# A change to a kernel

A Trainium2 kernel in raw Bass. Each change is traced through the code before it is run; then its result is given, and at the end why.

## The inputs

From the reference program:

~~~python
D_MODEL = 2048
BATCH = 1
SEQ = 256
DEPTH = 1
MIX_WIDTH = D_MODEL
ATTN_WIDTH = MIX_WIDTH // 2
CONV_WIDTH = MIX_WIDTH - ATTN_WIDTH
N_HEADS = 8
HEAD_DIM = ATTN_WIDTH // N_HEADS
QK_DIM = HEAD_DIM // 2
CONV_K = 3
D_FF = ((8 * D_MODEL + 3 * 256 - 1) // (3 * 256)) * 256
N_BUCKETS = 32
MAX_DISTANCE = 128
Q_BLOCK = 128
NORM_EPS = 1e-6
SUBLN_EPS = 1e-5
IN_COLS = 3 * ATTN_WIDTH + 3 * CONV_WIDTH
N_META = 16
HEAD_DIM_2 = 64
RWKV_HEADS = 16
RWKV_WIDTH = RWKV_HEADS * HEAD_DIM_2
FOX_HEADS = 16
FOX_WIDTH = FOX_HEADS * HEAD_DIM_2
DECAY_LORA = 96
AAA_LORA = 96
GATE_LORA = 256
D_FF_2 = -(-8 * D_MODEL // (3 * 256)) * 256
RMS_EPS = 1e-6
GN_EPS = 64e-5
ATTN_SCALE = HEAD_DIM_2 ** -0.5
RWKV_SPLITS = (RWKV_WIDTH, 2 * RWKV_WIDTH, 3 * RWKV_WIDTH,
               3 * RWKV_WIDTH + DECAY_LORA, 3 * RWKV_WIDTH + DECAY_LORA + AAA_LORA)
RWKV_COLS = 3 * RWKV_WIDTH + DECAY_LORA + AAA_LORA + GATE_LORA
FOX_SPLITS = (FOX_WIDTH, 2 * FOX_WIDTH, 3 * FOX_WIDTH)
def setup_inputs(seed=0):
    out = dict(first_inputs(seed))
    for name, value in second_inputs(seed + 1).items():
        if name != "x":
            out[name + "_2"] = value
    return out
def setup_inputs(seed=0):
    import zlib
    import numpy as np
    out = dict(_drawn_inputs(seed))
    spreads = {}
    factors = {'lambda_q1': 3.548,
     'lambda_q2': 56.63,
     'norm1_g_2': 2.999,
     'rwkv_w2_2': 8.0,
     'rwkv_a0_2': 7.363,
     'rwkv_k_k_2': 64.0,
     'rwkv_k_a_2': 5.288,
     'rwkv_gn_w_2': 30.381,
     'rwkv_gn_b_2': 64.0,
     'fox_q_norm_g_2': 8.0,
     'fox_k_norm_g_2': 8.0,
     'norm2_g_2': 8.0}
    for name, (base, spread) in spreads.items():
        noise = np.random.default_rng([zlib.crc32(name.encode()), seed]).standard_normal(out[name].shape)
        drawn = base * np.exp(spread * noise) if base else spread * noise
        out[name] = __import__('jax').numpy.asarray(drawn.astype(out[name].dtype))
    for name, factor in factors.items():
        out[name] = (out[name] * factor).astype(out[name].dtype)
    return out
~~~

## The kernel

This version passes the check below. Parts that the changes do not touch are left out, as marked.

~~~python
import itertools
import math
from contextlib import ExitStack
import numpy as np
import concourse.bass as bass
from concourse import mybir
P = 128
D = 2048
SEQ = 256
META = 16
TOK = META + SEQ
KT = D // P
# ... lines 13 to 29 left out
SIDE_BANK = 6
# ... lines 31 to 33 left out
MASKED = -1e30
# ... lines 35 to 43 left out
def constants():
    p = np.arange(P)
    parts = {}
# ... lines 47 to 84 left out
    parts["line_mask"] = np.tile(np.where(dist >= 0, 0.0, MASKED), (P, 1))
# ... lines 86 to 96 left out
    def did(self, step):
        self.next += 1
        assert self.steps[step] == self.next, (step, self.steps[step], self.next)
        return self.sem, 1
    def after(self, step):
        return self.sem, self.steps[step]
class Linear:
    def __init__(self, iters, units, first_unit, first_tile, tiles_per_iter):
        self.iters, self.units = iters, units
        self.u0, self.t0, self.tiles = first_unit, first_tile, tiles_per_iter
# ... lines 107 to 111 left out
def transformer_pair_kernel(nc, a, out, table_at):
    ctx = ExitStack()
    with ctx:
        sb = lambda name, shape, dt=F32: ctx.enter_context(nc.sbuf_tensor(name, shape, dt))
        sem = lambda name: ctx.enter_context(nc.semaphore(name))
# ... lines 117 to 126 left out
        rstd = sb("rstd", [P, TOK])
        inv = sb("inv", [P, TOK])
# ... lines 129 to 138 left out
        psum = ctx.enter_context(nc.psum_tensor("psum", [P, 8, 512], F32))
# ... lines 140 to 156 left out
        X = slice(META, TOK)
        def cols(w, kt0, col, step, width=UNIT_C):
            v = w.rearrange("(k p) n -> p k n", p=P)
            def src(i):
                c = bass.ds(col + step * i, width) if step else slice(col, col + width)
# ... lines 162 to 166 left out
        def rows(w, col):
            v = w.rearrange("(i k p) n -> p i k n", p=P, k=UNIT_K)
            def src(i):
                return v[:, bass.ds(i, 1), :, col:col + UNIT_C].rearrange("p i k n -> p (i k) n")
# ... lines 171 to 178 left out
        plan = [
            ("w_in", 6, [cols(w_in, k, 0, UNIT_C) for k in full], 4),
            ("conv", 24, tiles_of(w_in, CONV_BLOCKS), 1),
# ... lines 182 to 185 left out
            ("rkv", 6, [cols(w_in2, k, 0, UNIT_C) for k in full], 4),
            ("lora", 1, [cols(w_in2, k, 3072, 0, 448) for k in full], 4),
            ("fox", 24, tiles_of(w_in2, [FOX0 + P * n for n in range(24)]), 1),
            ("gates", 32, tiles_of(w_in2, [GATE0 + P * n for n in range(32)]), 1),
# ... lines 190 to 194 left out
        L, u, t, d, n_side = {}, 0, 0, 0, 0
# ... lines 196 to 207 left out
        L["rkv"].unrolled = 6
        L["lora"].extra = [cols(w_in2, k, GATE0 - LANES, 0, 64) for k in full]
        L["lora"].width = UNIT_C
# ... lines 211 to 216 left out
        acc_free = sem("acc_free")
# ... lines 218 to 227 left out
        def wait(eng, s, value):
            if not isinstance(value, int) or value > 0:
                eng.wait_ge(s, value)
        def stream_sp(lin):
            n = len(lin.units)
            def body(i):
                for s, src in enumerate(lin.units):
                    u = lin.u0 + n * i + s
# ... lines 236 to 247 left out
        def unit_hi(lin, i, s, halves=range(2)):
            n, wd = len(lin.units), lin.width
            u = lin.u0 + n * i + s
            nc.scalar.wait_ge(raw_ready[s % RAW], 16 * (lin.u0 // RAW + (n // RAW) * i + s // RAW + 1))
# ... lines 252 to 258 left out
        def unit_lo(lin, i, s, halves=range(2)):
            n, wd = len(lin.units), lin.width
            u = lin.u0 + n * i + s
# ... lines 262 to 267 left out
        def products(dst, w1, w0, k, tok, first, last, wide=False):
            pe, n = nc.tensor, tok.stop - tok.start
            if wide:
                both_parts = act[:, :, k, tok]
                pe.matmul(dst.rearrange("p (h n) -> p h n", h=2), w1, both_parts, start=first, stop=False,
# ... lines 273 to 275 left out
            pe.matmul(dst, w1, act_hi[:, k, tok], start=first, stop=False, skip_group_check=True)
            pe.matmul(dst, w1, act_lo[:, k, tok], start=False, stop=False, skip_group_check=True)
            return pe.matmul(dst, w0, act_hi[:, k, tok], start=False, stop=last, skip_group_check=True)
        def unit_mm(lin, i, s, tiles, k0, tok, start, stop, first_of_bank=None, back=3, bank_wait={},
                    by_k=None, mid={}):
            pe = nc.tensor
            u = lin.u0 + len(lin.units) * i + s
            def begin(m, place):
                if start and place is not None and place >= 0:
                    wait(pe, acc_free, lin.t0 + lin.tiles * i + place - back)
                    if m in bank_wait:
                        pe.wait_ge(*bank_wait[m])
            if by_k is not None:
                for k in range(UNIT_K):
# ... lines 290 to 292 left out
                    for m, (dst, c, wd, place) in enumerate(tiles):
# ... lines 294 to 296 left out
                        mm = products(dst, w1, w0, k0 + k, tok, start and k == 0,
                                      stop and k == UNIT_K - 1, lin in wide)
# ... lines 299 to 305 left out
            for m, (dst, c, wd, place) in enumerate(tiles):
# ... lines 307 to 309 left out
                for k in range(UNIT_K):
                    w1, w0 = w_hi[:, s % 2, k, c:c + wd], w_lo[:, s % 2, k, c:c + wd]
                    first = start and k == 0 and (first_of_bank is None or first_of_bank[m])
                    mm = products(dst, w1, w0, k0 + k, tok, first, stop and k == UNIT_K - 1, lin in wide)
# ... lines 314 to 317 left out
        def wait_tile(lin, i, g, m):
            if m == 3:
                size = len(lin.units) * 4 // max(lin.tiles, 4)
                nc.vector.wait_ge(unit_used, lin.u0 + len(lin.units) * i + size * (g + 1))
# ... lines 322 to 326 left out
        def run_hooks(hooks, i, s):
            if isinstance(i, int):
                for f in list(hooks.get((i, s), ())) + list(hooks.get(s, ()) if i == 0 else ()):
                    f()
        def stream_act(lin, hooks={}, after_unit={}, made=0):
            def body(i):
                for s in range(len(lin.units)):
                    run_hooks(hooks, i, s)
                    if not isinstance(i, int) or i > 0 or s >= made:
# ... lines 336 to 340 left out
        def stream_dve(lin, evac, hooks={}, made=0, ahead=None, apart=()):
            n, groups = len(lin.units), lin.tiles // 4
            size = n // groups
            def body(i):
                for s in range(n):
                    run_hooks(hooks, i, s)
                    if not isinstance(i, int) or (i > 0 or s >= made) and (i, s) not in apart:
                        unit_lo(lin, i, s)
                    if s % size == 0:
# ... lines 350 to 352 left out
                        elif not isinstance(i, int) or i > 0:
                            evac(i - 1, groups - 1)
                run_hooks(hooks, i, n)
            repeat(nc.vector, lin.iters, body, lin.unrolled)
            if ahead:
                ahead()
            evac(lin.iters - 1, groups - 1)
        def stream_pe(lin, tok, hooks={}, widths=(P,) * 4, ks=None, made=0, bank_wait={}, by_k=None,
# ... lines 361 to 368 stand in the diff
                        continue
                    g, k = divmod(s, size)
                    c = np.cumsum((0,) + widths)
                    bank = first_bank(lin, i, g)
                    tiles = [(psum[0:widths[m], bank + m, 0:ntok], int(c[m]), widths[m], 4 * g + m)
                             for m in range(4)]
                    if lin.extra:
                        tiles = [(psum[0:96, 4, 0:ntok], UNIT_C - 96, 96, -1)] + tiles
                    k0 = ks[s] if ks else UNIT_K * k
                    apart = lin in by_turns or bank and lin is L["w_in"]
                    unit_mm(lin, i, s, tiles, k0, tok, k == 0, k == size - 1, back=7 if apart else 3,
                            mid=mid.get((i, s) if isinstance(i, int) else None, {}),
                            bank_wait=bank_wait.get((i, s) if isinstance(i, int) else None, {}),
                            by_k=by_k if isinstance(i, int) and i == 0 and g == 0 else None)
# ... lines 383 to 388 stand in the diff
                return 4
            if lin not in by_turns:
                return 0
            return 4 * (1 - (g if lin.tiles == 8 else i % 2))
# ... lines 393 to 397 left out
        def side_sp(*lins):
            for lin in lins:
                for u in range(lin.u0, lin.u1):
                    nc.sync.wait_ge(lo_ready, 2 * (u - RAW + 1))
                    nc.sync.dma_start(side_view(w_raw, u % RAW, 0, KT), lin.units[0](u - lin.u0)) \
                        .then_inc(raw_ready[u % RAW], 16)
        def side_count(lin, u):
            return lin.s0 + u - lin.u0
# ... lines 406 to 409 left out
        def side_hi(first, lin, u, n):
            if n == 0:
                nc.scalar.wait_ge(raw_ready[u % RAW], 16 * (u // RAW + 1))
            if n == 3 or u < first + 2:
# ... lines 414 to 423 left out
        def side_mm(lin, u, q, tok):
            pe, t = nc.tensor, u - lin.u0
            if q == 0:
                pe.wait_ge(acc_free, lin.t0 + t - 1)
            if q % 2 == 0:
                pe.wait_ge(*quarter_ready(side_lo_ready, lo_ready, lin, u, q // 2))
            hi, lo = side_view(w_hi, u % 2, 0, KT), side_view(w_lo, u % 2, 0, KT)
            dst = psum[:, SIDE_BANK + t % 2, 0:tok.stop - tok.start]
            for k in (2 * q, 2 * q + 1):
                pe.matmul(dst, hi[:, k], act_hi[:, k, tok], start=k == 0, stop=False,
                          skip_group_check=True)
                pe.matmul(dst, hi[:, k], act_lo[:, k, tok], start=False, stop=False,
                          skip_group_check=True)
                mm = pe.matmul(dst, lo[:, k], act_hi[:, k, tok], start=False, stop=k == KT - 1,
                               skip_group_check=True)
            if q == 7:
                mm.then_inc(unit_used, 1)
# ... lines 441 to 450 stand in the diff
            u, q = (u + 1, 3) if q == 0 else (u + 2, q - 1)
            return units[u] + (q,) if u < len(units) else None
        def side_units(lins):
            return [(lin, u) for lin in lins for u in range(lin.u0, lin.u1)]
        def side_act(*lins):
            units = side_units(lins)
            for n in range(7):
                side_hi(lins[0].u0, *units[n // 4], n % 4)
                if n == 3:
                    yield
            for n in range(4 * len(units)):
                nxt = side_next(units, n)
                if nxt:
                    side_hi(lins[0].u0, *nxt)
                yield
                yield
        def side_dve(*parts):
            units = side_units([lin for lin, evac in parts])
            evacs = {lin.u0: evac for lin, evac in parts}
# ... lines 470 to 473 left out
            for n in range(4 * len(units)):
                lin, u = units[n // 4]
                if n % 4 == 0 and n:
                    nc.vector.wait_ge(unit_used, u)
                    lin, u = units[n // 4 - 1]
                    evacs[lin.u0](u - lin.u0)
# ... lines 480 to 486 left out
            evacs[lin.u0](u - lin.u0)
        def beside(side):
            def go(n=None):
                while n != 0 and next(side, "end") != "end":
                    n = n and n - 1
            return go
        def ready_beside(side):
            next(side)
            return beside(side)
# ... lines 496 to 502 left out
        def down_act(lin, act_base):
            def body(i, slot):
                if isinstance(i, int) and i == 0:
                    nc.scalar.wait_ge(unit_used, lin.u0 - 3)
                    nc.scalar.wait_ge(hid_done, hid_ready(lin)[1] - L["ffn"].iters + 1)
                else:
                    nc.scalar.wait_ge(unit_used, lin.u0 + 4 * (i - 1))
                    nc.scalar.wait_ge(*hid_ready(lin))
                nc.scalar.activation(act_hi[:, 4 * slot:4 * slot + 4, X], hid[:, bass.ds(4 * i, 4), :],
# ... lines 512 to 515 left out
        def down_lo(lin, act_base, i, slot):
            nc.vector.wait_ge(act_hi_ready, act_base + i + 1)
            nc.vector.tensor_tensor(act_lo[:, 4 * slot:4 * slot + 4, X],
                                    hid[:, bass.ds(4 * i, 4), :],
# ... lines 520 to 524 left out
        def down_dve(lin, act_base, last=lambda s: None):
            def body(i, slot):
                if not isinstance(i, int) or i > 0:
                    down_lo(lin, act_base, i, slot)
                for s in range(1, 4):
                    unit_lo(lin, i, s)
                    if isinstance(i, int) and i == lin.iters - 1:
# ... lines 532 to 535 left out
        def down_pe(lin, lo_base, before_last=lambda s: None):
            def body(i, slot):
                nc.tensor.wait_ge(act_lo_ready, lo_base + i + 1)
                first = isinstance(i, int) and i == 0
                last = isinstance(i, int) and i == lin.iters - 1
                for s in range(4):
                    if first and s < 2:
                        nc.tensor.wait_ge(acc_free, lin.t0 - 2 + 2 * s)
# ... lines 544 to 546 left out
                    unit_mm(lin, i, s, tiles, 4 * slot, X, first, last, [True, False] * 2)
# ... lines 548 to 554 left out
        def hid_ready(lin):
            return hid_done, (L["ffn"].iters if lin is L["down"] else 2 * L["ffn"].iters)
        def take_tiles(lin, i, g, dst, op1=None):
            for m in range(4):
                wait_tile(lin, i, g, m)
                nc.vector.tensor_tensor(dst(m), psum[:, first_bank(lin, i, g) + m, 0:SEQ], rstd[:, X],
                                        ALU.mult).then_inc(acc_free, 1)
        scaled = sem("scaled")
        def add_halves(lin, i, g, dst):
            for m in range(4):
                wait_tile(lin, i, g, m)
                nc.vector.tensor_reduce(dst(m), psum[:, first_bank(lin, i, g) + m]
                                        .rearrange("p (h n) -> p n h", h=2), AX, ALU.add) \
                    .then_inc(acc_free, 1)
        def ffn_evac(lin, q):
            n = lin.iters * q
            by_token = rstd[:, X].unsqueeze(1).broadcast_to([P, 4, SEQ])
            def evac(i, g):
                part = up_n if g else gate_n
                add_halves(lin, i, g, lambda m: part[:, m])
                nc.vector.wait_ge(acc_free, lin.t0 + 8 * i + 4 * g + 4)
                nc.vector.tensor_tensor(part, part, by_token, ALU.mult) \
                    .then_inc(scaled, 1)
                if g == 1:
                    nc.vector.wait_ge(silu_done, n + i + 1)
                    nc.vector.wait_ge(scaled, 2 * (n + i + 1))
                    nc.vector.tensor_tensor(hid[:, bass.ds(4 * i, 4), :], gate_s, up_n, ALU.mult) \
# ... lines 582 to 592 left out
        sum_sq = sb("sum_sq", [P, TOK])
        def norm_inv(name, tok, bank=4):
            n = tok.stop - tok.start
            def f():
                nc.vector.wait_ge(mean_done, NORM[name] + 1)
                nc.vector.tensor_scalar(inv[:, tok], psum[:, bank, 0:n], 1.0 / D, RMS_EPS,
                                        ALU.mult, ALU.add).then_inc(var_done, 1)
                nc.vector.wait_ge(var_done, NORM[name] + 1)
                nc.vector.reciprocal(inv[:, tok], inv[:, tok]).then_inc(inv_done, 1)
            return f
        def norm_rstd(name, tok):
            def f():
                nc.scalar.wait_ge(inv_done, NORM[name] + 1)
                nc.scalar.activation(rstd[:, tok], inv[:, tok], ACT.Sqrt).then_inc(rstd_done, 1)
            return f
        ACT_BASE, LO_BASE, at, at_lo = {}, {}, 0, 0
        for n in ("w_in", "w_out", "ffn", "down", "rkv", "branch", "w_o", "ffn2", "down2"):
# ... lines 610 to 613 left out
        def parts_free(name, k):
            if name in PREV:
                nc.scalar.wait_ge(unit_used, L[PREV[name]].u1 - 3 + k // 4)
            elif name == "rkv":
                nc.scalar.wait_ge(unit_used, L["down"].u1)
            elif name == "branch":
                last = side_count(L["gates"], L["gates"].u1 - 1)
                if k < 12:
                    nc.scalar.wait_ge(side_used, 3 * last + k // 4 + 1)
                else:
                    nc.scalar.wait_ge(unit_used, L["gates"].u1)
        def part_hi(name, src, k, tok, gain=None):
            if k % 4 == 0:
                parts_free(name, k)
            nc.scalar.activation(act_hi[:, k, tok], src, ACT.Copy,
                                 scale=1.0 if gain is None else gain).then_inc(act_hi_ready, 1)
        def part_lo(name, src, k, tok, gain=None):
            nc.vector.wait_ge(act_hi_ready, ACT_BASE[name] + k + 1)
            hi = act_hi[:, k, tok].bitcast(F32)
            if gain is None:
# ... lines 634 to 659 left out
        class GroupNorm:
            def __init__(self, nth, tok, squares=None, parts=None, bank=4):
                self.nth, self.tok, self.bank = nth, tok, bank
                self.squares, self.parts = (SQ, n_part) if squares is None else (squares, parts)
# ... lines 664 to 666 left out
            def group_part(self, g):
# ... lines 668 to 672 left out
                v.tensor_tensor(self.parts[:, g, 0:n], one[:, 0], one[:, 1], ALU.add).then_inc(group_sum, 1)
            def group_mean(self):
                n = self.tok.stop - self.tok.start
                for g in range(4):
                    nc.tensor.wait_ge(group_sum, 4 * self.nth + g + 1)
                    mm = nc.tensor.matmul(psum[:, self.bank, 0:n], ones[:, :], self.parts[:, g, 0:n],
                                          start=g == 0, stop=g == 3)
                mm.then_inc(mean_done, 1)
        class Post(GroupNorm):
# ... lines 682 to 685 left out
            def square(self, g):
                nc.scalar.wait_ge(acc_free, self.t0 + 4 * g + 4)
# ... lines 688 to 693 left out
            def square_last(self):
                for k in range(12, KT):
                    nc.scalar.wait_ge(acc_free, self.t0 + k + 1)
# ... lines 697 to 718 left out
            def rstd(self):
                nc.vector.wait_ge(post_std, self.q + 1)
                nc.vector.reciprocal(rstd[:, X], inv[:, X]).then_inc(post_rstd, 1)
# ... lines 722 to 772 left out
        def copy_tiles(lin, i, g, dst):
            for m in range(4):
                wait_tile(lin, i, g, m)
                nc.vector.tensor_copy(dst(m), psum[:, m, 0:SEQ]).then_inc(acc_free, 1)
# ... lines 777 to 803 left out
        def start_sp():
            sp = nc.sync
            sp.dma_start(meta_in[0:META], a["meta_tokens_2"]).then_inc(s_meta, 16)
# ... lines 807 to 887 left out
        def start_pe_lines(n):
            pe = nc.tensor
            if n == 0:
                pe.wait_ge(s_line, 32)
                pe.wait_ge(acc_free, L["w_in"].t0 + 8)
# ... lines 893 to 993 left out
        def mixer_pe(side):
# ... lines 995 to 997 left out
            pe.wait_ge(acc_free, L["w_in"].t1)
# ... lines 999 to 1063 left out
        def mixer_act(side):
# ... lines 1065 to 1124 left out
            s.activation(rstd[:, X], inv[:, X], ACT.Sqrt).then_inc(*at_act.did("crstd"))
# ... lines 1126 to 1130 left out
        def mixer_dve(side):
# ... lines 1132 to 1183 left out
            def conv(*tiles):
                for j in tiles:
                    v.wait_ge(*at_act.after(("y", j)))
                    for tap in (1, 2):
                        if tap == 2:
                            v.wait_ge(*at_dve.after(("conv1", j)))
                        v.scalar_tensor_tensor(out=gc_t[:, j, tap:SEQ], in0=hc_t[:, j, 0:SEQ - tap],
                                               scalar=va(W_CONV + CT * (2 - tap) + j),
                                               in1=gc_t[:, j, tap:SEQ], op0=ALU.mult, op1=ALU.add) \
                            .then_inc(*at_dve.did((f"conv{tap}", j)))
            def by_gate(n):
                c = slice(2 * n, 2 * n + 2)
                v.wait_ge(acc_free, L["conv"].t0 + 16 + 2 * n + 2)
# ... lines 1197 to 1199 left out
            conv(0, 1, 2)
# ... lines 1201 to 1206 left out
            conv(3)
# ... lines 1208 to 1216 left out
            conv(4, 5)
            side(4)
            conv(6, 7)
# ... lines 1220 to 1238 left out
            v.tensor_scalar(inv[:, X], psum[:, 5, 0:SEQ], 1.0 / 1024, RMS_EPS, ALU.mult, ALU.add) \
                .then_inc(*at_dve.did("cvar"))
            v.wait_ge(*at_dve.after("cvar"))
            v.reciprocal(inv[:, X], inv[:, X]).then_inc(*at_dve.did("cinv"))
            v.wait_ge(*at_act.after("crstd"))
            for j0 in (0, 4):
                for j in range(j0, j0 + 6):
                    if j < j0 + 4:
                        v.scalar_tensor_tensor(out=hc_t[:, j], in0=gb_t[:, j], scalar=va(G_CONV + j),
                                               in1=rstd[:, X], op0=ALU.mult, op1=ALU.mult) \
# ... lines 1249 to 1253 left out
        def conv_evac(t):
# ... lines 1255 to 1257 left out
            nc.vector.tensor_tensor(dst, psum[:, SIDE_BANK + t % 2, 0:SEQ], rstd[:, X], ALU.mult) \
                .then_inc(acc_free, 1)
            if CT <= t < 2 * CT:
                nc.vector.wait_ge(acc_free, L["conv"].t0 + t + 1)
# ... lines 1262 to 1266 left out
        def mixer_pool():
# ... lines 1268 to 1272 left out
            for h in range(H):
# ... lines 1274 to 1276 left out
                src = bass.AP(tensor=line.tensor, offset=line.offset + P - 1,
                              ap=[[SEQ + P - 1, P], [1, SEQ]])
                g.dma_start(bias[:, h % 2], src).then_inc(bias_loaded[h % 2], 16)
        def stream_sp_first(lin):
            with nc.sync.Fori(1, lin.iters) as i:
                for n, src in enumerate(lin.units):
                    wait(nc.sync, lo_ready, 2 * (lin.u0 + len(lin.units) * i + n - RAW + 1))
                    nc.sync.dma_start(w_raw[:, n % RAW, :, :], src(i)).then_inc(raw_ready[n % RAW], 16)
        def down_sp(lin):
            def body(i):
                for s, src in enumerate(lin.units):
                    w = src(i)
                    nc.sync.wait_ge(lo_ready, 2 * (lin.u0 + 4 * i + s - RAW + 1))
# ... lines 1290 to 1292 left out
        def down_copy(lin, s):
            for m in range(4 * s, 4 * s + 4):
# ... lines 1295 to 1298 left out
                nc.vector.tensor_copy(f_out[:, m], down_out(m)).then_inc(acc_free, 1)
        ALL = slice(0, TOK)
        PIECES = [slice(0, META), slice(META, META + P), slice(META + P, TOK)]
        BLOCK2_IN = ("rkv", lambda k: vb(G_N1 + k), ALL)
        def take(lin, i, g, dst, tok, widths=(P,) * 4):
            n = tok.stop - tok.start
            for m in range(4):
                wait_tile(lin, i, g, m)
                w = widths[m]
                nc.vector.tensor_tensor(dst(m)[0:w], psum[0:w, first_bank(lin, i, g) + m, 0:n],
                                        rstd[0:w, tok], ALU.mult) \
                    .then_inc(acc_free, 1)
        ZP = TOK + 1
        z = area(0, 28, ZP)
        at0 = 28 * ZP
# ... lines 1314 to 1319 left out
        mh = [slice(32 * h, 32 * h + META) for h in range(2)]
# ... lines 1321 to 1341 left out
        def zt(n):
            return z[:, n, 1:ZP]
# ... lines 1344 to 1346 left out
        rw_dve_steps = ["zero", "om"] + [("z", n) for n in range(24)] + ["ones_row"]
# ... lines 1348 to 1359 left out
        for j in range(8):
            rw_dve_steps += [(n, j) for n in ["ld", "a", "t1", "kf", "kkn", "rk", "b", "bh", "kh", "ah", "rh",
                                              "bv"] + INV_DVE
                             + ["x0", "u0", "s0", "sh1", "x1", "u1", "sd", "s1", "sh2", "x2", "u2",
# ... lines 1364 to 1379 left out
        for j in range(8):
            rw_pe_steps += [(n, j) for n in ["sums", "bonus", "toks", "gram"] + PE_INV
                            + ["x0", "u0", "s0", "x1", "u1", "y1s1", "x2", "u2", "y2"]]
            rw_pe_steps += [(n, j + 1) for n in ("logits", "kkspread") if j < 7] + [("yc", j)]
        rw_pe_steps += ["ysum"] + [("out", j) for j in range(8)]
        rd, ra, rp = (Order(sem(n), s) for n, s in (("rwkv_dve", rw_dve_steps), ("rwkv_act", rw_act_steps),
                                                    ("rwkv_pe", rw_pe_steps)))
        fox_dram = nc.dram_tensor("fox_rows", [24, P, TOK], F32, kind="Internal").ap()
# ... lines 1388 to 1401 stand in the diff
            def slices(j):
                b, c = j % 2, slice(j * P, (j + 1) * P)
                if j >= 2:
                    g.wait_ge(*rp.after(("logits", j - 2)))
# ... lines 1406 to 1408 left out
            def gate_slices(j):
                b, c = j % 2, slice(j * P, (j + 1) * P)
# ... lines 1411 to 1421 left out
            for t in range(24):
# ... lines 1423 to 1425 left out
                g.wait_ge(acc_free, L["fox"].t0 + t + 1)
                g.dma_start(fox_dram[t], fox_stage[t % 4]).then_inc(spilled[t % 4], 16)
# ... lines 1428 to 1443 left out
        def rwkv_pe(side):
# ... lines 1445 to 1454 left out
            def front(j):
# ... lines 1456 to 1465 left out
                pe.matmul(psum[:, 1, 0:TOK], a2s[0:LORA, b], z[0:LORA, 25, 1:ZP], start=True, stop=True) \
# ... lines 1467 to 1476 left out
            for j in range(8):
# ... lines 1478 to 1495 left out
                hs = [slice(h * RHD, (h + 1) * RHD) for h in range(2)]
                for n, src in enumerate((bh[:, 0:META], kh[:, 0:META], zt(16 + j)[:, 0:META])):
# ... lines 1498 to 1504 left out
                for c in range(2):
                    t0, t1 = META + c * P, META + c * P + 64
# ... lines 1507 to 1515 left out
                for n, src in enumerate((kh, bh)):
                    for h, r in enumerate(hs):
                        mm = pe.matmul(psum[mh[h], 4, n * META:(n + 1) * META], src[r, 0:META],
                                       ar[r, 0, 0:META], start=True, stop=True)
# ... lines 1520 to 1578 left out
                pe.matmul(psum[:, 1, 0:RHD], inv_m_all[:, 0:2].rearrange("p n t -> p (n t)"), xs[:, 0],
                          start=True, stop=True) \
                    .then_inc(*rp.did(("u0", j)))
                side(1)
                pe.wait_ge(*rd.after(("u0", j)))
# ... lines 1584 to 1658 left out
        def shifted(n):
            rows = rows_of(n)
            nc.scalar.wait_ge(acc_free, L["rkv"].t0 + n + 1)
            if n == 0:
                nc.scalar.wait_ge(*rd.after("zero"))
# ... lines 1664 to 1668 left out
        def lerp(n):
            v, rows = nc.vector, rows_of(n)
            v.wait_ge(*ra.after(("zm", n)))
            v.scalar_tensor_tensor(out=z[0:rows, n, 1:ZP], in0=z[0:rows, n, 1:ZP],
                                   scalar=om[0:rows, n:n + 1], in1=shifts[n % 3][0:rows],
# ... lines 1674 to 1680 stand in the diff
        def lerps(f, i, s):
            some = lambda ns: [lambda n=n: f(n) for n in ns]
            t = 4 * (i - 1)
            at = lambda s: s if i == 6 else (i, s)
# ... lines 1685 to 1690 left out
        def rwkv_act(side):
# ... lines 1692 to 1708 left out
            s.activation(tw[0:LORA, :], z[0:LORA, 24, 1:ZP], ACT.Tanh).then_inc(*ra.did("tanh"))
            s.activation(sg, z[:, 26:28, 1 + META:ZP], ACT.Sigmoid).then_inc(*ra.did("sigm"))
# ... lines 1711 to 1715 left out
            for j in range(8):
                PEA = lambda n: rp.after((n, j))
                s.wait_ge(*PEA("logits"))
                s.activation(ld[0:META, 0], psum[0:META, 0, 0:P], ACT.Tanh, scale=0.5)
# ... lines 1720 to 1728 left out
                s.activation(to_mid, psum[:, 3, META:META + P + 1:P], ACT.Exp, scale=-1.0)
                s.activation(from_mid, psum[:, 4, META - 1:META + P:P], ACT.Exp) \
# ... lines 1731 to 1773 left out
            s.activation(y_sq, z[:, 0:8, 1 + META:ZP], ACT.Square).then_inc(*ra.did("ysq"))
# ... lines 1775 to 1781 left out
            side(16)
            s.wait_ge(*rd.after("yinv"))
            s.activation(rows_kk[:, 0:SEQ], rows_kk[:, 0:SEQ], ACT.Sqrt).then_inc(*ra.did("yr"))
            side(16)
        def rwkv_dve(side):
            v = nc.vector
            v.memset(tw[LORA:LORA + 1, :], 1.0).then_inc(*rd.did("ones_row"))
            v.memset(gm0, 0.0)
            v.memset(tokm, 0.0)
            v.memset(inv_m_all, 0.0)
            v.tensor_scalar(half_a0[:, :], vec[:, 1, V_A0:V_A0 + 8], 0.5, None, ALU.mult)
            for n in range(24, 28):
                lerp(n)
            v.memset(gm, 0.0).then_inc(*rd.did("gm_zero"))
# ... lines 1796 to 1802 left out
            for j in range(8):
# ... lines 1804 to 1807 left out
                v.tensor_scalar(ld[0:META, 0], ld[0:META, 0], 0.5, 0.5, ALU.mult, ALU.add)
# ... lines 1809 to 1845 left out
                def both_sizes(h, meta=True):
                    hc = slice(2 * h, 2 * h + 2)
# ... lines 1848 to 1861 left out
                for h in heads:
                    gram_mask(0, h).then_inc(*D_(("gram", h)))
                    if h:
                        for n in heads:
                            ins = v.tensor_tensor(gm0[mh[n], :, mh[n]],
                                                  psum[mh[n], 4, 0:2 * META].rearrange("p (n t) -> p n t", n=2),
                                                  mask[mh[n], mh[n]].unsqueeze(1).broadcast_to([META, 2, META]),
# ... lines 1869 to 1916 left out
                v.wait_ge(*PEA("u0"))
                v.tensor_copy(us[0:PAIR, 0], psum[0:PAIR, 1, 0:RHD]) \
                    .then_inc(*D_("u0"))
# ... lines 1920 to 1955 left out
                v.tensor_copy(zt(j)[:, META:TOK], psum[:, 3, 0:SEQ]).then_inc(*D_("yc"))
# ... lines 1957 to 1966 left out
            for j in range(8):
                yj = zt(j)[:, META:TOK]
# ... lines 1969 to 1972 left out
                v.scalar_tensor_tensor(out=yj, in0=yj, scalar=vb(V_GNB + j), in1=zt(16 + j)[:, META:TOK],
# ... lines 1974 to 1980 left out
        V_ROWS = 16 * ZP
        fsq = [area(28 * ZP, 8, TOK), area(V_ROWS, 8, TOK)]
        at0 = V_ROWS
        fs_s = [place(2, META + P + TOK) for _ in range(2)]
        fwm = place(2, SEQ)
        assert at0 <= 24 * ZP
# ... lines 1987 to 1995 left out
        qn = [inv[:, 0:SEQ], tab[:, table_at["head_sum"][0]:table_at["head_center"][1]]]
        kn = [scan_tab[:, 768:768 + TOK], sum_sq]
        c_rows = sem("c_rows")
        vt = lam_in[:, :, :].rearrange("p a b -> p (a b)").rearrange("p (a b) -> p a b", a=2)
        N1, N2 = META + P, TOK
        fr = slice(32, 32 + LANES)
# ... lines 2002 to 2016 left out
        qk_rows = (slice(0, LANES), slice(32, 32 + LANES))
        def fox_dve_f():
            v = nc.vector
            v.tensor_tensor(flk[fr], psum[fr, 4, 0:TOK], rstd[fr, :], ALU.mult).then_inc(*fd.did("f1"))
# ... lines 2021 to 2035 left out
        def fox_dve(side):
# ... lines 2037 to 2040 left out
            v.tensor_copy(lft[0:META, 0:1], psum[0:META, 1, 0:LANES].unsqueeze(1))
# ... lines 2042 to 2196 left out
        def fox_pe(side):
# ... lines 2198 to 2218 left out
            for j in range(8):
                for n, rows in enumerate((slice(0, 32), qk_rows[1])):
# ... lines 2221 to 2227 left out
            def values(j):
# ... lines 2229 to 2232 left out
                pe.transpose(psum[0:META, 2, 2 * P:3 * P], fv[:, j, PIECES[0]], ident) \
                    .then_inc(*fp.did(("v", j)))
            for j in range(9):
# ... lines 2236 to 2260 left out
                for h in range(2):
                    w1, w2 = fs[:, h, 0:N1], fs[:, h, N1:]
                    pe.transpose(psum[:, h, 0:P], w1[:, META:N1], ident)
                    pe.transpose(psum[:, h, P:2 * P], w2[:, META:N1], ident)
                    pe.transpose(psum[:, h, 2 * P:3 * P], w2[:, N1:TOK], ident)
                    pe.transpose(psum[0:META, 3, 2 * h * P:(2 * h + 1) * P], w1[:, 0:META], ident)
                    mm = pe.transpose(psum[0:META, 3, (2 * h + 1) * P:(2 * h + 2) * P], w2[:, 0:META],
# ... lines 2268 to 2276 left out
                hs = [slice(h * RHD, (h + 1) * RHD) for h in range(2)]
                for h, r in enumerate(hs):
                    pe.matmul(psum[r, 2, 0:SEQ], vtm[0:META, r], fwm[0:META, h], start=True, stop=False,
# ... lines 2280 to 2299 left out
        gate_parts = [z[:, 8:16, 0:SEQ], area(after_gm, 6, SEQ), area(24 * ZP, 4, SEQ),
                      area(28 * ZP, 14, SEQ)]
# ... lines 2302 to 2304 left out
        assert len(gate_tiles) == 32 and 28 * ZP + 14 * SEQ <= after_gm
# ... lines 2306 to 2308 left out
        def y_src(k):
            return zt(k)[:, META:TOK] if k < 8 else fq[:, k - 8, X]
        def gates_evac(t):
# ... lines 2312 to 2319 left out
            v.tensor_tensor(gate_tiles[t], psum[:, SIDE_BANK + t % 2:SIDE_BANK + t % 2 + 1, 0:SEQ],
                            rstd[:, X].unsqueeze(1), ALU.mult).then_inc(acc_free, 1)
        def gates_sigmoid(n):
            nc.scalar.wait_ge(acc_free, L["gates"].t0 + 18 if n < 2 else L["gates"].t1)
# ... lines 2324 to 2327 left out
        def branch_evac(i, g):
            lin, v = L["branch"], nc.vector
            if isinstance(i, int) and i == 0:
                v.wait_ge(gates_done, g + 1)
            for m in range(4):
# ... lines 2333 to 2336 left out
                v.tensor_tensor(dst, psum[:, b:b + 1, 0:SEQ], gate_tiles[KT * g + 4 * i + m], ALU.mult) \
                    .then_inc(acc_free, 1)
            if g == 1:
                v.wait_ge(acc_free, lin.t0 + 8 * i + 8)
                part = merged[:, 4 * i:4 * i + 4]
                v.tensor_tensor(part, part, gated, ALU.add).then_inc(merged_done, 1)
        def add_evac(i, g):
            lin, v = L["w_o"], nc.vector
            for m in range(4):
                wait_tile(lin, i, g, m)
                t, b = res[:, bass.ds(4 * i + m, 1), X], first_bank(lin, i, g) + m
                v.tensor_tensor(t, psum[:, b:b + 1, 0:SEQ], t, ALU.add).then_inc(acc_free, 1)
        y_out = area(0, 2, D)
        end_pe, end_cp, stored = sem("end_pe"), [sem("end_act"), sem("end_dve")], sem("stored")
        def down2_add(g):
            lin = L["down2"]
            for m in range(4 * g, 4 * g + 4):
# ... lines 2354 to 2357 left out
                nc.vector.tensor_tensor(res[:, m, X], down_out(m), res[:, m, X], ALU.add) \
                    .then_inc(acc_free, 1)
        def end_transpose(g):
            nc.tensor.wait_ge(acc_free, L["down2"].t1 - KT + 4 * g + 4)
            for b in range(2):
                for j in range(4):
                    mm = nc.tensor.transpose(psum[:, 2 * g + b, j * P:(j + 1) * P],
                                             res[:, 4 * g + j, META + b * P:META + (b + 1) * P], ident)
# ... lines 2366 to 2374 left out
        def end_sp():
            for g in range(4):
                c = slice(512 * g, 512 * g + 512)
# ... lines 2378 to 2385 left out
        def last_square(g):
            nc.scalar.wait_ge(acc_free, L["w_o"].t0 + 4 * g + 4)
# ... lines 2388 to 2392 left out
        def _(sp):
# ... lines 2394 to 2396 left out
            side_sp(L["conv"])
# ... lines 2398 to 2400 left out
            stream_sp(L["rkv"])
            stream_sp(L["lora"])
            side_sp(L["fox"], L["gates"])
# ... lines 2404 to 2409 left out
        def _(pe):
            start_pe_x(0)
            start_pe_x(1)
            stream_pe(L["w_in"], X, both(
                {1: [lambda: start_pe_x(2)], 2: [lambda: start_pe_x(3)]},
                {4: [pre.group_mean, start_pe_vec1]},
# ... lines 2416 to 2422 stand in the diff
                      ks=W_OUT_K, mid={(0, 0): {2: mixer_conv_sum}})
            p.mean_last()
            stream_pe(L["ffn"], X, {4: [p.group_mean]}, by_k=LO_BASE["ffn"],
                      bank_wait={(0, 4): p.bank_wait()})
            p = posts[1]
            down_pe(L["down"], LO_BASE["down"], lambda s: s > 2 and p.mean_part(0))
            p.mean_part(1)
            p.mean_last()
            stream_pe(L["rkv"], ALL, {4: [p.group_mean]}, by_k=LO_BASE["rkv"],
# ... lines 2432 to 2438 stand in the diff
            stream_pe(L["w_o"], X, parts_wait("w_o"))
            stream_pe(L["ffn2"], X, both(parts_wait("ffn2"), {4: [last_norm.group_mean]}),
                      bank_wait={(0, 4): {LAST_MEAN: (var_done, NORM["n2"] + 1)}})
            down_pe(L["down2"], LO_BASE["down2"], lambda s: s > 1 and end_transpose(s - 2))
# ... lines 2443 to 2445 left out
        def _(act):
# ... lines 2447 to 2454 left out
            mixer_act(ready_beside(side_act(L["conv"])))
# ... lines 2456 to 2467 left out
            unit_hi(L["rkv"], 0, 0)
# ... lines 2469 to 2472 left out
            stream_act(L["rkv"], both(p.act_hooks((1, 2)), all_lerps(shifted, 2)), made=2)
            stream_act(L["lora"], lerps(shifted, 6, 2))
            side = ready_beside(side_act(L["fox"], L["gates"]))
# ... lines 2476 to 2487 left out
            for k in range(KT):
                if k == 8:
                    unit_hi(L["ffn2"], 0, 1)
                if k % 4 == 0:
                    act.wait_ge(acc_free, L["w_o"].t0 + k + 4)
# ... lines 2493 to 2500 left out
        def _(v):
# ... lines 2502 to 2504 left out
            def to_proj(i, g):
                if isinstance(i, int) and i == 0:
# ... lines 2507 to 2510 left out
                take_tiles(lin, i, g, lambda m: proj[:, bass.ds(4 * i + m, 1), :])
            stream_dve(lin, to_proj, both(
# ... lines 2513 to 2516 left out
                {at: [lambda n=n: start_dve_lines(n)] for n, at in enumerate(((2, 2), (2, 3), (2, 4), (3, 1)))}),
                       made=1, apart=[(1, 1)],
                       ahead=lambda: sides.append(ready_beside(side_dve((L["conv"], conv_evac)))))
# ... lines 2520 to 2526 left out
            def ffn_take(i, g):
                if isinstance(i, int) and i == 0 and g == 0:
# ... lines 2529 to 2541 left out
            unit_lo(L["rkv"], 0, 0)
            down_copy(L["down"], 3)
            def to_z(first, widths=(P,) * 4):
                def evac(i, g):
# ... lines 2546 to 2553 stand in the diff
            stream_dve(L["lora"], to_z(24, lora_w), lerps(lerp, 6, 3), made=1,
                       ahead=lambda: sides.append(ready_beside(side_dve((L["fox"], fox_evac),
                                                                        (L["gates"], gates_evac)))))
            fox_dve_f()
# ... lines 2558 to 2580 left out
            def ffn2_take(i, g):
                if isinstance(i, int) and i == 0 and g == 0:
# ... lines 2583 to 2628 left out
~~~

## The check

Each version is built for the chip and then run in the instruction-level simulator with its race detector on. The run must end, and the outputs must be finite and agree with the reference within bounds. A version can fail by a data race, a semaphore race, a deadlock, NaN or inf, wrong values, a read of memory that it has not written, or a refusal by the build. The simulator fills memory that was never written with NaN and refuses most reads of bytes that still belong to an earlier tile. The race detector takes semaphore waits and drains, with what follows from them, as order. Queue order serves between TensorE's matmuls and transposes, except in the row-tile case below; on another engine it does not order a compute instruction's write after an earlier compute instruction's read, whatever the distance. It also counts as data races, when nothing orders them, two engines on one PSUM bank and 32-partition quadrant, reads included; two matmuls from different row tiles of one tiling mode into one bank and quadrant; and two Pool instructions in which different Q7 cores both read or both write the same 16 partitions, the cores being counted from each operand's start partition. A wait on an engine's compute instruction covers its earlier compute instructions. Most reads of SBUF or PSUM bytes last written under another tensor's name are refused, padding included.

## Change 1, to the kernel above

~~~diff
--- before.py
+++ after.py
@@ -361,8 +361,10 @@
                       mid={}):
             n, groups = len(lin.units), lin.tiles // 4
             size = n // groups
-            ntok = 512 if lin in wide else tok.stop - tok.start
+            all_tok = tok
             def body(i):
+                tok = R_TOK if r_tiles(lin, i) else all_tok
+                ntok = 512 if lin in wide else tok.stop - tok.start
                 for s in range(n):
                     run_hooks(hooks, i, s)
                     if isinstance(i, int) and i == 0 and s < made:
@@ -383,6 +385,9 @@
                 run_hooks(hooks, i, n)
             repeat(nc.tensor, lin.iters, body, lin.unrolled)
         wide = [L[n] for n in ("ffn", "ffn2")]
+        R_TOK = slice(META - 2, TOK)
+        def r_tiles(lin, i):
+            return lin is L["rkv"] and isinstance(i, int) and i < 2
         by_turns = [L[n] for n in ("ffn", "rkv", "branch", "w_o", "ffn2")]
         def first_bank(lin, i, g):
             if lin is L["w_in"] and isinstance(i, int) and i == 1:
@@ -441,10 +446,10 @@
             elif q % 2:
                 mm.then_inc(side_used, 1)
         def side_pe(*parts):
-            for lin, tok in parts:
+            for lin, tok_of in parts:
                 for u in range(lin.u0, lin.u1):
                     for q in range(8):
-                        side_mm(lin, u, q, tok)
+                        side_mm(lin, u, q, tok_of(u - lin.u0))
                         yield
         def side_next(units, n):
             u, q = divmod(n, 4)
@@ -1388,14 +1393,17 @@
         spilled = [sem(f"spilled{n}") for n in range(4)]
         fox_loaded = sem("fox_loaded")
         fox_stage = [sum_sq[:, :], inv[:, :], z[:, 26, 1:ZP], z[:, 27, 1:ZP]]
+        def fox_tok(t):
+            return X if t < 8 else ALL
         def fox_evac(t):
             v = nc.vector
             if t in (2, 3):
                 v.wait_ge(*ra.after("sigm"))
             if t >= 4:
                 v.wait_ge(spilled[t % 4], 16 * (t // 4))
-            v.tensor_tensor(fox_stage[t % 4], psum[:, SIDE_BANK + t % 2, 0:TOK], rstd[:, :], ALU.mult) \
-                .then_inc(acc_free, 1)
+            tok = fox_tok(t)
+            v.tensor_tensor(fox_stage[t % 4][:, tok], psum[:, SIDE_BANK + t % 2, 0:tok.stop - tok.start],
+                            rstd[:, tok], ALU.mult).then_inc(acc_free, 1)
         def rwkv_pool():
             g = nc.gpsimd
             w2, a2, g2, w0 = a["rwkv_w2_2"][0], a["rwkv_a2_2"][0], a["rwkv_g2_2"][0], a["rwkv_w0_2"]
@@ -1674,7 +1682,8 @@
                                    op0=ALU.mult, op1=ALU.add).then_inc(*rd.did(("z", n)))
         def lerp_ready():
             v = nc.vector
-            v.memset(z[:, :, 0:1], 0.0).then_inc(*rd.did("zero"))
+            v.memset(z[:, 0:8, 0:1 + R_TOK.start], 0.0)
+            v.memset(z[:, 8:28, 0:1], 0.0).then_inc(*rd.did("zero"))
             v.tensor_scalar(om, vec[:, 1, MU_RKV:MU_RKV + 28], -1.0, 1.0, ALU.mult, ALU.add) \
                 .then_inc(*rd.did("om"))
             v.wait_ge(*rd.after("om"))
@@ -2416,7 +2425,7 @@
                 {(2, n + 1): [lambda n=n: start_pe_lines(n)] for n in range(4)}),
                 bank_wait={(1, 0): {2: start_dve.after("vec1"), 3: (var_done, NORM["pre"] + 1)}},
                 by_k=LO_BASE["w_in"])
-            mixer_pe(beside(side_pe((L["conv"], X))))
+            mixer_pe(beside(side_pe((L["conv"], lambda t: X))))
             p = posts[0]
             stream_pe(L["w_out"], X, both(parts_wait("w_out"),
                                           {(g + 1, 3): [lambda g=g: p.mean_part(g)] for g in range(2)}),
@@ -2432,7 +2441,7 @@
                       bank_wait={(1, 0): p.bank_wait()})
             pe.wait_ge(acc_free, L["rkv"].t1 - 4)
             stream_pe(L["lora"], ALL, widths=lora_w)
-            side = beside(side_pe((L["fox"], ALL), (L["gates"], X)))
+            side = beside(side_pe((L["fox"], fox_tok), (L["gates"], lambda t: X)))
             rwkv_pe(side)
             fox_pe(side)
             stream_pe(L["branch"], X, parts_wait("branch"), ks=[0, 4, 8, 12], made=2)
@@ -2546,8 +2555,9 @@
                     if first == 0 and isinstance(i, int) and i == 0:
                         unit_lo(L["rkv"], 1, 1)
                         posts[1].norm_inv()
-                    take(L["lora" if first else "rkv"], i, g,
-                         lambda m: z[:, bass.ds(first + 4 * i + m, 1), 1:ZP], ALL, widths)
+                    lin = L["lora" if first else "rkv"]
+                    tok = R_TOK if r_tiles(lin, i) else ALL
+                    take(lin, i, g, lambda m: z[:, bass.ds(first + 4 * i + m, 1), 1 + tok.start:ZP], tok, widths)
                 return evac
             stream_dve(L["rkv"], to_z(0), both(p.dve_hooks(), {(1, 0): [lerp_ready]}, all_lerps(lerp, 3)), made=1, apart=[(1, 1)],
                        ahead=lambda: unit_lo(L["lora"], 0, 0))
~~~

### Trace

1. The diff in order.
- `stream_pe`: `tok` and `ntok` become per-iteration values inside `body`. This touches the `act_hi`/`act_lo` slices and the PSUM columns.
- New `R_TOK = slice(14, 272)` and `r_tiles`, true for `rkv` with integer `i < 2`.
- `side_pe`: the token slice becomes a function of the tile number.
- `fox_tok` and `fox_evac`: tiles 0 to 7 use `X` (16:272). This touches `fox_stage`, banks 6 and 7, and `rstd`.
- `lerp_ready`: one memset becomes two, over `z[:, 0:8, 0:15]` and `z[:, 8:28, 0:1]`.
- The two `side_pe` calls pass functions.
- `to_z`: `take` gets `tok`, and its destination starts at `1 + tok.start`.

2. `stream_pe`. `body` now assigns `tok`, so the name is local, and it is set in the first line from `all_tok` or `R_TOK`. `unit_mm(lin, i, s, tiles, k0, tok, ...)` receives that local. For `rkv`, `L["rkv"].unrolled = 6`, and `repeat` takes that count with 6 iterations, so every `i` should be an integer.
- Trips 0 and 1: 258 columns, 1032 bytes of a 2048-byte bank.
- Trips 2 to 5: 272 columns.
- `lora` is not `rkv` and stays at 272; `ffn` keeps 512.

`R_TOK` and `r_tiles` are defined before any stream function is called. The moving operand starts at column 14, a multiple of the 4-byte element. Destination width and moving width both come from `tok`, so they agree.

3. `to_z` evacuation. `evac(0)` and `evac(1)` take tiles 0 to 7. Each reads `psum[..., 0:258]` times `rstd[0:w, 14:272]` and writes `z[:, n, 15:273]`, 258 columns on every side. `evac(2)`, tiles 8 to 11, writes 1:273. PE and DVE use the same predicate on the same iteration number (DVE passes `i - 1`), so no trip reads 272 columns where 258 were written. `wait_tile` and `acc_free` counts are unchanged.

4. Are the missing r columns written before `shifted` and `lerp` read the full row? The memset covers indices 0 to 14 of tiles 0 to 7, and the take starts at 15: no gap, no overlap. The other memset leaves column 0 of tiles 8 to 27 as before. Only the second carries `.then_inc(*rd.did("zero"))`, but a wait on an engine's compute instruction covers its earlier compute instructions, so `nc.scalar.wait_ge(*rd.after("zero"))` for n = 0 covers both. `lerp` waits on `ra.after(("zm", n))`, issued after that wait, so the DVE read back is ordered through ACT.

5. Does the larger memset hit live bytes of an older user of the area? The hook is at (1, 0), as before. The old memset already touched column 0 of all 28 tiles at that point, offsets up to 7371. The new one reaches at most 7·273 + 14 = 1925 beyond column 0. A live buffer of 273 words or more there would already have been hit. Smaller aliases would sit in left-out lines, and nothing printed shows one.

6. Values of r. Token 16 is mixed with token 15, and both 14 and 15 are computed. Only tokens before 16 differ: 0 to 13 start from zeros, and 14 is mixed with zero. The printed output reads use META:TOK (`yj`, `y_src`). Meta r goes into finite products whose printed readers are outputs at meta positions. No wrong value follows from the printed lines.

7. `side_pe`. `tok_of(u - lin.u0)` gives the tile number, the same t that `side_mm` uses for `SIDE_BANK + t % 2`. Fox t = 0 to 7 writes 256 columns from `act_hi[:, k, 16:272]`; t = 8 to 23 writes 272. `conv` and `gates` get `X`. The generator still yields 8 times per unit, so the step counts hold.

8. `fox_evac`. For t = 0 it writes `sum_sq[:, 16:272]` from `psum[:, 6, 0:256]`. For t = 1 it writes `inv[:, 16:272]`; for t = 2 and 3, tokens 16:272 of z tiles 26 and 27. Shapes agree, and the `spilled` waits stay. What reads the stage? The unchanged Pool line `g.dma_start(fox_dram[t], fox_stage[t % 4])` moves the whole `[P, 272]` row, including columns 0:16, which `fox_evac` no longer writes for t < 8.

9. Who wrote those sixteen columns earlier, per slot?
- Slot 1, `inv`: `norm_inv` writes `inv[:, tok]`. Block 2 input is `ALL` and `take` reads `rstd[0:w, tok]` over all tokens, so its columns 0:16 should hold finite data, although the exact call is left out.
- Slots 2 and 3: `z[:, 26]` and `z[:, 27]` were written over 1:273 by the `lora` take and by `lerp(24..27)`. Finite.
- Slot 0, `sum_sq`: allocated by `sum_sq = sb("sum_sq", [P, TOK])`. Its printed uses are `fox_stage` and `kn`, and `kn` belongs to the later fox stage. The printed norm path goes through `SQ`, `n_part`, PSUM and `inv`, never `sum_sq`. Before the change, the t = 0 evacuation wrote all 272 columns.

10. Can another line close this? A writer could stand in left-out lines (for example 634 to 672 or 807 to 887). The printed ones give none, and the first full-width write into slot 0 is now t = 8, after the spills of t = 0 and t = 4. So the t = 0 spill reads 128 × 16 unwritten fp32 words, filled with NaN. That read is the fault, even if q at the meta tokens never reaches an output. `qn` is 256 wide for its first buffer, consistent with the values being unneeded.

11. Order of the spill. Pool waits `acc_free >= L["fox"].t0 + t + 1`, the evacuation's increment, and `spilled` protects reuse. The old content of `inv` and z was produced on DVE earlier and is covered by that wait. No race is added here.

12. Weighing. The r half closes: `z[:, 0:8, 0:1 + R_TOK.start]` meets the take at column 15. The fox half leaves a full-width DMA behind a partial write, and slot 0 has no printed earlier writer of columns 0:16. If no left-out line writes them, the t = 0 spill is met on every schedule, before any NaN could travel further. The forecast is a refused read of unwritten SBUF; the remaining doubt is a hidden earlier writer of `sum_sq`.

Verdict before the run: it reads memory that it has not written, or goes out of bounds (chance of passing: 38 in 100).

### Result

The version read memory that it had not written, or went out of bounds.

~~~text
RuntimeError: Attempt to read data for sbuf tensor sum_sq (id: 24) accessed memory that's partially uninitialized
~~~

## Trying a fix

Steps 9 and 10 found this fault: `sum_sq` in the message is `fox_stage[0]`, whose columns 0:16 stay unwritten at t = 0 before the full-row spill. The repair here is to define them; `fox_evac` keeps the old write's place, and all four slots are covered.

~~~diff
--- before.py
+++ after.py
@@ -1403,4 +1403,6 @@
                 v.wait_ge(spilled[t % 4], 16 * (t // 4))
             tok = fox_tok(t)
+            if t < 4:
+                v.memset(fox_stage[t][:, 0:META], 0.0)
             v.tensor_tensor(fox_stage[t % 4][:, tok], psum[:, SIDE_BANK + t % 2, 0:tok.stop - tok.start],
                             rstd[:, tok], ALU.mult).then_inc(acc_free, 1)
~~~

For t = 0 to 3 the memset writes columns 0:16, behind the same waits as the old full-width write. The following evacuation's `acc_free` increment covers it, and tiles 4 to 7 leave the zeros in place. The `[P, 272]` spills are then defined, and no count moves. Zero q at meta tokens should stay finite with the norm's epsilon, likely, since that code is left out. A hidden second fault in the r half is the main doubt. Chance of passing: 80 in 100.

The patched version passed the check.

The run confirms that defining columns 0:16 clears the message; the patched version was not run on a chip. The patch cures the fault and keeps 256-column evacuations for fox tiles 0 to 7, at the price of four small memsets. Only slot 0 was shown to need one: slots 2 and 3 already held finite data by step 9, and the need in slot 1 was not tested alone. Another place is a narrower spill, but the readers of `fox_dram` are left out. If none of them uses columns 0:16 of tiles 0 to 7, the zeros change no output and serve only the check.

## Why change 1 failed

The deciding rule is the checker's: most reads of unwritten memory, this DMA's included, are refused, whether or not the values are used later. Before the change, the evacuation wrote `[:, :]` from 272 PSUM columns and so protected the same DMA. What a chip would copy from those bytes is not shown here. They are likely never used, but the readers of `fox_dram` are left out, and the chip case is not run.

The trace in hindsight. Steps 8 to 10 decided it, and they hold. Step 9 rested on left-out lines for `inv` ("should hold finite data"); the message names only `sum_sq`, and since the patched version zeroes the first sixteen columns of all four slots, the result does not settle whether those of `inv` had been written. Step 10's open doubt, a hidden earlier full writer of `sum_sq`, is settled: there was none. Steps 5 and 6 also leaned on unprinted lines, for the memory under the larger memset and for the readers of r at meta tokens; the patched version keeps both edits and passed, in the simulator only.

To carry over. When a change narrows the write into a staging buffer, check whether the unchanged DMA out of it still reads the full row, and for each rotating slot find who wrote the dropped columns before its first transfer.
